# Y stage of the SSM branch: block-diagonal G staging replaced by per-group 64-row matmuls into two PSUM banks, double-buffered t0, earlier start

A Trainium2 kernel in Tile, reviewed for correctness before it was run.

## The reference

~~~python
import math
import jax, jax.numpy as jnp
from jax import lax
import numpy as np
D_MODEL = 2048
BATCH = 1
SEQ = 256
DEPTH = 2
CHUNK = 64
Q_BLOCK = 128
D_MIX = D_MODEL
D_ATT = D_MIX // 2
D_SSM = D_MIX - D_ATT
N_HEADS = 8
HEAD_DV = D_ATT // N_HEADS
HEAD_DK = HEAD_DV // 2
SSM_GROUP = 16
N_GROUPS = D_SSM // SSM_GROUP
STATE = 64
N_BUCKETS = 32
MAX_DISTANCE = 128
EPS = 1e-6
NEG_INF = -1e30
D_IN = 4 * D_ATT + 2 * D_SSM
kernel_name = "hybrid_diffattn_s5_parallel_heads"
def lambda_init_fn(layer_idx):
    return 0.8 - 0.6 * math.exp(-0.3 * layer_idx)
def rmsnorm(x, g):
    xf = x.astype(jnp.float32)
    y = xf * lax.rsqrt(jnp.mean(xf * xf, axis=-1, keepdims=True) + EPS)
    return (y * g.astype(jnp.float32)).astype(x.dtype)
def t5_bucket(rel):
    half = N_BUCKETS // 2
    max_exact = half // 2
    n = jnp.abs(rel)
    nf = jnp.maximum(n, 1).astype(jnp.float32)
    large = max_exact + (jnp.log(nf / max_exact) / math.log(MAX_DISTANCE / max_exact)
                         * (half - max_exact)).astype(jnp.int32)
    large = jnp.minimum(large, half - 1)
    return jnp.where(rel > 0, half, 0) + jnp.where(n < max_exact, n, large)
def diff_attention(q, k, v, lam, rel_bias):
    bsz, seq = q.shape[0], q.shape[1]
    scale = HEAD_DK ** -0.5
    k_pos = jnp.arange(seq, dtype=jnp.int32)
    k_chunk = k_pos // CHUNK
    table = rel_bias.astype(jnp.float32)
    def one_block(i):
        start = i * Q_BLOCK
        qb = lax.dynamic_slice_in_dim(q, start, Q_BLOCK, axis=1)
        q_pos = start + jnp.arange(Q_BLOCK, dtype=jnp.int32)
        logits = jnp.einsum("bqhmd,bkhmd->bmhqk", qb, k).astype(jnp.float32) * scale
        bias = jnp.transpose(table[t5_bucket(k_pos[None, :] - q_pos[:, None])], (2, 0, 1))
        allowed = k_chunk[None, :] <= (q_pos // CHUNK)[:, None]
        logits = jnp.where(allowed, logits + bias, NEG_INF)
        p = jax.nn.softmax(logits, axis=-1)
        w = p[:, 0] - lam * p[:, 1]
        return jnp.einsum("bhqk,bkhd->bqhd", w.astype(v.dtype), v)
    out = lax.map(one_block, jnp.arange(seq // Q_BLOCK, dtype=jnp.int32))
    return jnp.transpose(out, (1, 0, 2, 3, 4)).reshape(bsz, seq, N_HEADS, HEAD_DV)
def _diag_linear_combine(e1, e2):
    a1r, a1i, b1r, b1i = e1
    a2r, a2i, b2r, b2i = e2
    ar = a2r * a1r - a2i * a1i
    ai = a2r * a1i + a2i * a1r
    br = a2r * b1r - a2i * b1i + b2r
    bi = a2r * b1i + a2i * b1r + b2i
    return (ar, ai, br, bi)
def s5_ssm(u, a_re, a_im, log_dt, b_re, b_im, c_re, c_im, d_skip):
    f32 = jnp.float32
    bsz, seq = u.shape[0], u.shape[1]
    uf = u.astype(f32)
    ug = uf.reshape(bsz, seq, N_GROUPS, SSM_GROUP)
    a_re = a_re.astype(f32)
    a_im = a_im.astype(f32)
    b_re = b_re.astype(f32)
    b_im = b_im.astype(f32)
    dt = jnp.exp(log_dt.astype(f32))[:, None]
    mag = jnp.exp(dt * a_re)
    ab_re = mag * jnp.cos(dt * a_im)
    ab_im = mag * jnp.sin(dt * a_im)
    den = a_re * a_re + a_im * a_im
    nr = ab_re - 1.0
    cf_re = (nr * a_re + ab_im * a_im) / den
    cf_im = (ab_im * a_re - nr * a_im) / den
    bb_re = cf_re[..., None] * b_re - cf_im[..., None] * b_im
    bb_im = cf_re[..., None] * b_im + cf_im[..., None] * b_re
    bu_re = jnp.einsum("gpc,bsgc->bsgp", bb_re, ug)
    bu_im = jnp.einsum("gpc,bsgc->bsgp", bb_im, ug)
    at_re = jnp.broadcast_to(ab_re, (1, seq, N_GROUPS, STATE))
    at_im = jnp.broadcast_to(ab_im, (1, seq, N_GROUPS, STATE))
    _, _, h_re, h_im = lax.associative_scan(
        _diag_linear_combine, (at_re, at_im, bu_re, bu_im), axis=1)
    y = (jnp.einsum("gcp,bsgp->bsgc", c_re.astype(f32), h_re)
         - jnp.einsum("gcp,bsgp->bsgc", c_im.astype(f32), h_im))
    return y.reshape(bsz, seq, D_SSM) + d_skip.astype(f32) * uf
def setup_inputs(seed: int = 0) -> dict:
    key = jax.random.key(seed)
    ks = jax.random.split(key, 20)
    f32 = jnp.float32
    nrm = lambda k, shape, s: jax.random.normal(k, shape, f32) * s
    x = jax.random.normal(ks[0], (BATCH, SEQ, D_MODEL), f32)
    rel_bias = nrm(ks[1], (N_BUCKETS, N_HEADS), 0.1)
    pre_norm_g = 1.0 + nrm(ks[2], (DEPTH, D_MODEL), 0.02)
    post_norm_g = 1.0 + nrm(ks[3], (DEPTH, D_MODEL), 0.02)
    w_in = nrm(ks[4], (DEPTH, D_MODEL, D_IN), D_MODEL ** -0.5)
    lambda_q1 = nrm(ks[5], (DEPTH, HEAD_DK), 0.1)
    lambda_k1 = nrm(ks[6], (DEPTH, HEAD_DK), 0.1)
    lambda_q2 = nrm(ks[7], (DEPTH, HEAD_DK), 0.1)
    lambda_k2 = nrm(ks[8], (DEPTH, HEAD_DK), 0.1)
    subln_g = 1.0 + nrm(ks[9], (DEPTH, HEAD_DV), 0.02)
    ssm_a_re = -0.5 + nrm(ks[10], (DEPTH, N_GROUPS, STATE), 0.01)
    ssm_a_im = (math.pi * jnp.arange(STATE, dtype=f32))[None, None, :] + nrm(ks[11], (DEPTH, N_GROUPS, STATE), 0.01)
    ssm_log_dt = jax.random.uniform(ks[12], (DEPTH, N_GROUPS), f32, math.log(1e-3), math.log(1e-1))
    ssm_b_re = nrm(ks[13], (DEPTH, N_GROUPS, STATE, SSM_GROUP), (2 * SSM_GROUP) ** -0.5)
    ssm_b_im = nrm(ks[14], (DEPTH, N_GROUPS, STATE, SSM_GROUP), (2 * SSM_GROUP) ** -0.5)
    ssm_c_re = nrm(ks[15], (DEPTH, N_GROUPS, SSM_GROUP, STATE), (2 * STATE) ** -0.5)
    ssm_c_im = nrm(ks[16], (DEPTH, N_GROUPS, SSM_GROUP, STATE), (2 * STATE) ** -0.5)
    ssm_d = nrm(ks[17], (DEPTH, D_SSM), 1.0)
    w_glu = nrm(ks[18], (DEPTH, D_SSM, 2 * D_SSM), D_SSM ** -0.5)
    w_out = nrm(ks[19], (DEPTH, D_MIX, D_MODEL), D_MIX ** -0.5)
    return {"x": x, "rel_bias": rel_bias, "pre_norm_g": pre_norm_g, "post_norm_g": post_norm_g,
            "w_in": w_in, "lambda_q1": lambda_q1, "lambda_k1": lambda_k1,
            "lambda_q2": lambda_q2, "lambda_k2": lambda_k2, "subln_g": subln_g,
            "ssm_a_re": ssm_a_re, "ssm_a_im": ssm_a_im, "ssm_log_dt": ssm_log_dt,
            "ssm_b_re": ssm_b_re, "ssm_b_im": ssm_b_im, "ssm_c_re": ssm_c_re,
            "ssm_c_im": ssm_c_im, "ssm_d": ssm_d, "w_glu": w_glu, "w_out": w_out}
def reference(x, rel_bias, pre_norm_g, post_norm_g, w_in, lambda_q1, lambda_k1,
              lambda_q2, lambda_k2, subln_g, ssm_a_re, ssm_a_im, ssm_log_dt,
              ssm_b_re, ssm_b_im, ssm_c_re, ssm_c_im, ssm_d, w_glu, w_out):
    bsz, seq = x.shape[0], x.shape[1]
    split_at = [D_ATT, 2 * D_ATT, 3 * D_ATT, 4 * D_ATT, 4 * D_ATT + D_SSM]
    for l in range(DEPTH):
        h = rmsnorm(x, pre_norm_g[l])
        proj = jnp.einsum("bsd,de->bse", h, w_in[l])
        q, k, v, z_att, u, z_ssm = jnp.split(proj, split_at, axis=-1)
        lam_init = lambda_init_fn(l)
        lam = (jnp.exp(jnp.sum(lambda_q1[l].astype(jnp.float32) * lambda_k1[l].astype(jnp.float32)))
               - jnp.exp(jnp.sum(lambda_q2[l].astype(jnp.float32) * lambda_k2[l].astype(jnp.float32)))
               + lam_init)
        q = q.reshape(bsz, seq, N_HEADS, 2, HEAD_DK)
        k = k.reshape(bsz, seq, N_HEADS, 2, HEAD_DK)
        v = v.reshape(bsz, seq, N_HEADS, HEAD_DV)
        o_att = diff_attention(q, k, v, lam, rel_bias)
        o_att = rmsnorm(o_att, subln_g[l]) * (1.0 - lam_init)
        o_att = o_att.reshape(bsz, seq, D_ATT) * jax.nn.silu(z_att)
        y = s5_ssm(u, ssm_a_re[l], ssm_a_im[l], ssm_log_dt[l], ssm_b_re[l], ssm_b_im[l],
                   ssm_c_re[l], ssm_c_im[l], ssm_d[l]).astype(x.dtype)
        g = jnp.einsum("bsc,ce->bse", jax.nn.gelu(y), w_glu[l])
        g_val, g_gate = jnp.split(g, 2, axis=-1)
        o_ssm = g_val * jax.nn.sigmoid(g_gate) * jax.nn.silu(z_ssm)
        mix = jnp.einsum("bsc,cd->bsd", jnp.concatenate([o_att, o_ssm], axis=-1), w_out[l])
        x = x + rmsnorm(mix, post_norm_g[l])
    return x
_drawn_inputs = setup_inputs
def setup_inputs(seed=0):
    import zlib
    import numpy as np
    out = dict(_drawn_inputs(seed))
    spreads = {}
    factors = {'subln_g': 2.802,
     'ssm_a_re': 8.0,
     'ssm_b_re': 3.039,
     'ssm_b_im': 3.097,
     'ssm_c_re': 3.063,
     'ssm_c_im': 3.01}
    for name, (base, spread) in spreads.items():
        noise = np.random.default_rng([zlib.crc32(name.encode()), seed]).standard_normal(out[name].shape)
        drawn = base * np.exp(spread * noise) if base else spread * noise
        out[name] = __import__('jax').numpy.asarray(drawn.astype(out[name].dtype))
    for name, factor in factors.items():
        out[name] = (out[name] * factor).astype(out[name].dtype)
    return out
~~~

## The kernel before

This version passed the check below.

Parts that the change does not touch are left out, as marked.

~~~python
import math
from collections import deque
from contextlib import ExitStack
import concourse.bass as bass
import concourse.tile as tile
from concourse import mybir
from concourse._compat import with_exitstack
from concourse.masks import make_identity
F32 = mybir.dt.float32
F32R = mybir.dt.float32r
I32 = mybir.dt.int32
AF = mybir.ActivationFunctionType
ALU = mybir.AluOpType
AX = mybir.AxisListType
DEPTH = 2
D = 2048
HEADS = 8
NPAIR = 32
EPS = 1e-6
NK = 3.0 / 16.0
DK = math.sqrt(D)
NEG = -1e30
MAGIC = 12582912.0
SC = 70
Y0 = (81, 80)
GB = 2
W1 = 1
W2 = 6
PG = 1
CAP = 1500.0
RES = 0.0
SA = 51
SD = 2
SB = (75, 65)
SE = (2, 2)
PB = (80, 79)
PD = (1, 1)
F0 = 7
EB = 400
W3 = 4
WB = 1
LT = 6
LB = 2
SX = 144
NA = 2
TPS = ([(0, 1024), (1024, 1024)], [(0, 512), (512, 768), (1280, 768)])
WY = 2
UB = 1500
YS = (3, 3)
GELU_C = math.sqrt(2.0 / math.pi)
BUCKET_STARTS = [0, 1, 2, 3, 4, 5, 6, 7, 8, 12, 16, 23, 32, 46, 64, 91]
COL = {"q": 0, "k": 1024, "v": 2048, "za": 3072, "u": 4096, "zs": 5120}
@with_exitstack
def hybrid_trunk(ctx: ExitStack, tc, x, rel_bias, pre_norm_g, post_norm_g, w_in, lambda_q1, lambda_k1,
                 lambda_q2, lambda_k2, subln_g, ssm_a_re, ssm_a_im, ssm_log_dt, ssm_b_re, ssm_b_im,
                 ssm_c_re, ssm_c_im, ssm_d, w_glu, w_out, onehot, out):
    nc = tc.nc
    V, A, P, G, SY = nc.vector, nc.scalar, nc.tensor, nc.gpsimd, nc.sync
    cp = ctx.enter_context(tc.tile_pool(name="cp", bufs=1))
    rp = ctx.enter_context(tc.tile_pool(name="rp", bufs=1))
    wp = ctx.enter_context(tc.tile_pool(name="wp", bufs=5))
    sp = ctx.enter_context(tc.tile_pool(name="sp", bufs=3))
    tp = ctx.enter_context(tc.tile_pool(name="tp", bufs=3))
    t5 = ctx.enter_context(tc.tile_pool(name="t5", bufs=2))
    ty = ctx.enter_context(tc.tile_pool(name="ty", bufs=1))
    scp = ctx.enter_context(tc.tile_pool(name="sc", bufs=1))
    st = ctx.enter_context(tc.tile_pool(name="st", bufs=2))
    pa = ctx.enter_context(tc.tile_pool(name="pa", bufs=4, space=bass.MemoryType.PSUM))
    pb = ctx.enter_context(tc.tile_pool(name="pb", bufs=4, space=bass.MemoryType.PSUM))
    dp = ctx.enter_context(tc.tile_pool(name="dp", bufs=1, space=bass.MemoryType.DRAM))
    def R(i, name, dt=F32):
        return rp.tile([128, 2048], dt, tag=f"r{i}", name=name)
    def R56(name, dt=F32):
        return rp.tile([128, 4096], dt, tag="r56", name=name)
    def side(name):
        return pb.tile([128, 512], F32, tag="side", name=name)
    def acc(name):
        return pa.tile([128, 512], F32, tag="acc", name=name)
    def tmp(name):
        return tp.tile([128, 256], F32, tag="tmp", name=name)
    def tmp5(name):
        return t5.tile([128, 512], F32, tag="tmp5", name=name)
    load = [0.0]
    pload = [0.0]
    def tpose(o, i, idn):
        P.transpose(o, i, idn)
        pload[0] += 0.85 * i.shape[0]
    def cost(o):
        n = 1
# ... lines 90 to 92 left out
        return 68 + n / 0.96
    def mm4(o, l, r, start, stop):
        n, m = r.shape[-1], l.shape[-1]
        pload[0] += max(4 * n, 512) / 2.4 / (128 // max(m, 32)) * (1.0 if m > 64 else 1.7)
        mm(o, l, r, start, stop)
    def mm(o, l, r, start, stop):
        P.matmul(o, lhsT=l, rhs=r, start=start, stop=stop, skip_group_check=True)
    def joined(a, scale=1.0):
        s = tmp("join")
        act(s, a[:, 256:512], AF.Copy, scale=scale)
        stt(s, a[:, 0:256], scale, s, ALU.mult, ALU.add)
        return s
    def pmul(o, a, b):
        G.tensor_tensor(o, a, b, op=ALU.mult)
    def tt(o, a, b, op):
        V.tensor_tensor(o, a, b, op=op)
        return cost(o)
    def mul(o, a, b):
        return tt(o, a, b, ALU.mult)
    def stt(o, a, s, b, op0, op1):
        V.scalar_tensor_tensor(out=o, in0=a, scalar=s, in1=b, op0=op0, op1=op1)
        return cost(o)
    def ts(o, a, s1, s2, op0, op1=None):
        if op1 is None:
            V.tensor_scalar(o, a, s1, None, op0=op0)
        else:
            V.tensor_scalar(o, a, s1, s2, op0=op0, op1=op1)
        return cost(o)
    def act(o, i, f, **kw):
        A.activation(out=o, in_=i, func=f, **kw)
    ident = cp.tile([128, 128], F32, name="ident")
    ones = cp.tile([128, 128], F32, name="ones")
    eye16 = cp.tile([128, 16], F32, name="eye16")
    bias = cp.tile([128, HEADS, 256], F32, name="bias")
    prm = cp.tile([128, 50], F32, name="prm")
    apow = cp.tile([128, 2, 64, 4], F32, name="apow")
    a4s = cp.tile([128, 2, 64], F32, name="a4s")
    cf = cp.tile([128, 2, 64], F32, name="cf")
    nlam = cp.tile([128, 2], F32, name="nlam")
    rbc = cp.tile([128, 256], F32, name="rbc")
    rst = cp.tile([128, 2, 2], F32, name="rst")
    ssx = cp.tile([128, 2, 5], F32, name="ssx")
    sso = cp.tile([128, 2, 5], F32, name="sso")
    t0t = cp.tile([128, 8, 112], F32, name="t0t")
    t0 = cp.tile([128, 2, 4, 4, 32], F32, name="t0")
    tabs = dp.tile([128, 3072], F32, name="tabs")
    tab = dp.tile([8, 384], F32, name="tab")
    uds = dp.tile([128, 2048], F32, name="uds")
    xsave = dp.tile([256, D], F32, name="xsave")
    pre_g = [prm[:, 16 * l:16 * l + 16] for l in range(2)]
    dsk = [prm[:, 32 + 8 * l:40 + 8 * l] for l in range(2)]
    subg = [prm[:, 48 + l:49 + l] for l in range(2)]
    w_in_v = [w_in[l].rearrange("(k p) c -> p k c", p=128) for l in range(2)]
    w_glu_v = [w_glu[l].rearrange("(k p) c -> p k c", p=128) for l in range(2)]
    w_out_v = [w_out[l].rearrange("(k p) c -> p k c", p=128) for l in range(2)]
    chunks = []
    for l in range(DEPTH):
        chunks += [(l, "U4", n) for n in range(4)] + [(l, "u", b) for b in range(4, 8)]
        for seg in ("q", "k"):
            chunks += [(l, seg, b) for b in range(8)]
        for n in range(2):
            for seg in ("v", "za"):
                chunks += [(l, seg, 4 * n + j) for j in range(4)]
        for seg, n in (("zs", 8), ("glu", 8), ("out", 16)):
            chunks += [(l, seg, b) for b in range(n)]
    NCH = len(chunks)
    LAYER = NCH // DEPTH
    raw = {}
    split = {}
    def emit_dma(hs):
        if hs >= 2 * NCH:
            return
        l, seg, b = chunks[hs // 2]
        h = hs % 2
        t = wp.tile([128, 1024], F32, tag="raw", name="raw")
        raw[hs] = t
        if seg in ("u", "q", "k", "zs"):
            c0 = COL[seg] + 128 * b
            src = w_in_v[l][:, 8 * h:8 * h + 8, c0:c0 + 128]
        elif seg == "glu":
            c0 = 1024 * (1 - h) + 128 * b
            src = w_glu_v[l][:, :, c0:c0 + 128]
        elif seg == "U4":
            src = w_in_v[l][:, 4 * b + 2 * h:4 * b + 2 * h + 2, COL["u"]:COL["u"] + 512]
# ... lines 177 to 179 left out
        else:
            k0, c0 = 4 * (b % 4) + 2 * h, COL[seg] + 512 * (b // 4)
            src = w_in_v[l][:, k0:k0 + 2, c0:c0 + 512]
        tv = t.rearrange("p (k c) -> p k c", k=src.shape[1])
        if hs == 0:
            for kk in range(2):
                SY.dma_start(out=tv[:, kk], in_=src[:, kk])
        else:
            SY.dma_start(out=tv, in_=src)
    weave = deque()
    late = {}
    urgent = deque()
    def fill(budget, force=False):
        while (budget > 0 and weave) or (urgent and (force or budget > 0)):
            if urgent:
# ... lines 195 to 204 left out
    def emit_hi(hs, halves=False):
# ... lines 206 to 214 left out
        elif hs == 2 * LAYER - LB:
            hold = rp.tile([128, 2048], F32R, tag="U", name="hold")
            hi = hold[:, 0:1024]
            late[hs] = hold[:, 1024:2048]
        else:
            hi = sp.tile([128, 1024], F32R, tag="hi", name="hi")
        for p in range(1 + halves):
            c = slice(512 * p, 512 * p + 512) if halves else slice(0, 1024)
            act(hi[:, c], raw[hs][:, c], AF.Copy)
        split[hs] = (hi, None)
    def emit_lo(hs, budget, halves=False):
# ... lines 226 to 228 left out
        lo = late[hs] if hs in late else sp.tile([128, 1024], F32R, tag="lo", name="lo")
        hf = hi.bitcast(F32)
        if (weave and budget > 0) or urgent:
            budget = UB if urgent else budget
            fill(budget / 3)
            for p in range(2):
                c = slice(512 * p, 512 * p + 512)
                tt(lo[:, c], src[:, c], hf[:, c], ALU.subtract)
                fill(budget / 3)
        elif halves:
            for p in range(2):
                c = slice(512 * p, 512 * p + 512)
                tt(lo[:, c], src[:, c], hf[:, c], ALU.subtract)
        else:
            tt(lo, src, hf, ALU.subtract)
        split[hs] = (hi, lo)
    def newton_ops(o, v, n, i=0):
        y = st.tile([128, n], F32, tag=f"nwy{n}{i}", name="nwy")
        h = st.tile([128, n], F32, tag=f"nwh{n}{i}", name="nwh")
# ... lines 248 to 259 left out
    S = {}
# ... lines 261 to 278 left out
    def run_second():
        room = 4
        again = True
        while again:
            again = False
            for g in list(gens):
                if waiting.get(g, 9) <= room:
                    room -= waiting[g]
                    advance(g)
                    again = True
    def until(key):
        while key not in S:
            yield
# ... lines 292 to 430 left out
    def prep_gen(l, slots, w_first):
        K = f"{l}"
# ... lines 433 to 465 left out
        if l == 0:
            zb = rp.tile([128, 4096], F32, tag="big", name="zb")
# ... lines 468 to 479 left out
        for b in range(8):
            for a in range(2):
                for q in range(4):
                    m = 4 * b + q
                    mm4(ps[32 * q:32 * q + 32, 64 * b:64 * b + 64], cmv[:, m, a], zv[m // 16][:, a, m % 16],
                       a == 0, a == 1)
        yield
        act(t0t[:, :, 0:64], ps.rearrange("p (b q) -> p b q", b=8), AF.Copy)
        yield
        dd = tcn[:, 896:1024].rearrange("p (b c) -> p b c", b=8)
# ... lines 490 to 492 left out
        if not w_first:
            yield from until("g" + K)
        wi = []
        while l and not S["wfree"]:
            yield
        for b in range(8):
            if b % 4 == 0:
                wi.append(R(wslots[b // 4], "wi"))
            yield 1
            ps = side("psw")
            for pp in range(2):
                m = 4 * b + 2 * pp
# ... lines 505 to 507 left out
            yield
            psv = ps.rearrange("p (h a g q) -> p h a g q", h=2, a=2, g=2)
            wv = wi[b // 4].rearrange("p (b h r a q) -> p b h r a q", b=4, h=2, r=2, a=2)[:, b % 4]
            for r in range(2):
                for g in range(2):
                    act(wv[64 * g:64 * g + 64, :, r], psv[64 * r:64 * r + 64, :, :, g], AF.Copy)
            if l and b == WB - 1:
                for _ in range(WY):
# ... lines 516 to 520 left out
    def z_ops(l, bv, zt, tcn):
        cfl = [cf[:, a, 32 * l:32 * l + 32] for a in range(2)]
        apl = [apow[:, a, 32 * l:32 * l + 32, :] for a in range(2)]
        for hf in range(2):
            zv = zt[hf].rearrange("p (a m e c) -> p a m e c", a=2, m=16, e=4)
            zl = zv[:, :, :, 3]
            ms = slice(16 * hf, 16 * hf + 16)
            br, bi = bv[:, 0, ms], bv[:, 1, ms]
            cr = cfl[0][:, ms].unsqueeze(2).to_broadcast([128, 16, 16])
# ... lines 530 to 547 left out
    def g_ops(l, ccv, tcn, gslots):
# ... lines 549 to 552 left out
        for hf in range(2):
            gc = R(gslots[hf], "gc")
            gv = gc.rearrange("p (m a e c) -> p m a e c", m=16, a=2, e=4)
            ms = slice(16 * hf, 16 * hf + 16)
            cc = [ccv[:, a, ms].unsqueeze(2).to_broadcast([128, 16, 4, 16]) for a in range(2)]
            ap = [apl[a][:, ms].unsqueeze(3).to_broadcast([128, 16, 4, 16]) for a in range(2)]
# ... lines 559 to 564 left out
            yield stt(gv[:, :, 1], gv[:, :, 1], -1.0, tg, ALU.mult, ALU.subtract)
            gs.append(gc)
        S[f"gc{l}"] = gs
        S[f"g{l}"] = True
    def build(l, m):
        xt = S["xt"]
        pss = [side("psx")]
        pss.append(side("psx") if m == 0 else pss[0])
        for t in range(2):
            for i in range(2):
                k = 2 * m + i
                tpose(pss[i][:, 256 * i + 128 * t:256 * i + 128 * t + 128], xt[t][:, 128 * k:128 * k + 128], ident)
        for i in range(2):
            k = 2 * m + i
            act(S["hthi"][:, k], pss[i][:, 256 * i:256 * i + 256], AF.Copy, scale=pre_g[l][:, k:k + 1])
        for i in range(2):
            k = 2 * m + i
            stt(S["htlo"][:, k], pss[i][:, 256 * i:256 * i + 256], pre_g[l][:, k:k + 1],
                S["hthi"].bitcast(F32)[:, k], ALU.mult, ALU.subtract)
    def rstd_gen(l):
        xt = S["xt"]
        for n in range(4):
            for t in range(2):
                j = tmp5("junk")
                act(j, xt[t][:, 512 * n:512 * n + 512], AF.Square, accum_out=ssx[:, t, n:n + 1])
            yield
        dg = tmp("dg")
        def ops():
            v = st.tile([128, 2], F32, tag="nv", name="nv")
            V.tensor_reduce(out=v, in_=ssx, axis=AX.X, op=ALU.add)
            yield 70
            yield from newton_ops(rst[:, 0], v, 2)
            yield ts(rst[:, 1], rst[:, 0], -0.5 * NK * DK, None, ALU.mult)
            yield ts(rst[:, 0], rst[:, 0], -NK * DK, None, ALU.mult)
# ... lines 599 to 601 left out
        urgent.append(ops())
        yield from until(f"rst{l}")
        yield 1
        ps = side("psr")
        mm4(ps[:, 0:256], ones, dg, True, True)
        act(rbc, ps[:, 0:256], AF.Copy)
        S[f"rbc{l}"] = True
        yield
    def u_store(b0):
        cut = lambda t: t.rearrange("p (m b c) -> p m (b c)", m=4, b=8)[:, :, 64 * b0:64 * b0 + 256]
        SY.dma_start(out=cut(uds), in_=cut(S["u"]))
    def u_load(b0):
        src = uds.rearrange("(q g n) (m r) -> g m n q r", q=4, g=2, m=4)
        dst = S["U"].rearrange("p (q b) c -> p q (b c)", q=4)
        c = slice(64 * b0, 64 * b0 + 256)
        for g in range(2):
            for m in range(4):
                r = 64 * g + 16 * m
                SY.dma_start(out=dst[r:r + 16, :, c], in_=src[g, m, :, :, c])
    def s_gen(l):
        yield from until(f"wi{l}")
        H = rp.tile([128, 2, NPAIR, 64], F32, tag="big", name="H")
        S["H"] = H
        G.memset(H[:, :, :, 0:1], 0.0)
        U = S["U"]
        for b in range(8):
            while b >= 4 and not S["u2"]:
                yield
            yield 1
            ps = side("pss")
            wi = S[f"wi{l}"][b // 4]
            for q in range(4):
                for a in range(2):
                    for g in range(2):
                        rows = slice(64 * g, 64 * g + 64)
                        c = 256 * a + 64 * q
                        mm4(ps[rows, c:c + 64], wi[rows, b % 4, 2 * q + a], U[rows, 8 * q + b], True, True)
            yield
            psv = ps.rearrange("p (a q c) -> p a q c", a=2, q=4)
            act(H[:, :, 4 * b:4 * b + 4, 1:64], psv[:, :, :, 0:63], AF.Copy)
        yield
        weave.append(scan_ops(l))
    def scan_ops(l):
        H = S["H"]
        ar = apow[:, 0, 32 * l:32 * l + 32, 3].unsqueeze(1).to_broadcast([128, 2, 32])
        ai = a4s[:, :, 32 * l:32 * l + 32]
        for s in range(2, 64):
            t1 = scp.tile([128, 2, 32], F32, tag="sc1", name="sc1")
            t2 = scp.tile([128, 2, 32], F32, tag="sc2", name="sc2")
            yield mul(t1, H[:, :, :, s - 1], ar) + SC
            yield mul(t2, H[:, ::-1, :, s - 1], ai)
            yield tt(t1, t1, H[:, :, :, s], ALU.add) + SC
            yield tt(H[:, :, :, s], t1, t2, ALU.add) + SC
        S[f"h{l}"] = True
    def y_gen(l, j):
        if j >= GB:
            yield from until(f"ym{l}{j - GB}")
        if j == 1:
            yield from until(f"att{l}7")
        if j < GB:
            S[f"G{j % GB}"] = R((0, 2)[j], "gm")
            G.memset(S[f"G{j % GB}"], 0.0)
        H, U, gm = S["H"], S["U"], S[f"G{j % GB}"]
        for k in range(2):
            b = 2 * j + k
            gc = S[f"gc{l}"][b // 4].rearrange("p (m c) -> p m c", c=16)[:, 32 * (b % 4):32 * (b % 4) + 32]
            gmv = gm[:, 1024 * k:1024 * k + 1024].rearrange("p (m c) -> p m c", c=32)
            act(gmv[0:64, :, 0:16], gc[0:64], AF.Copy)
            G.tensor_copy(gmv[64:128, :, 16:32], gc[64:128])
        yield 2
        pw = []
        for k in range(2):
            pw.append(side("psu"))
            for i in range(4):
                tpose(pw[k][0:64, 128 * i:128 * i + 128], t0t[:, 2 * j + k, 48 - 16 * i:112 - 16 * i], ident)
        yield
        for k in range(2):
            psv = pw[k].rearrange("p (i q g c) -> p i q g c", i=4, g=2, c=16)
            tv = t0[:, k].rearrange("p q i c -> p i q c")
            for g in range(2):
                act(tv[64 * g:64 * g + 64, :, :, 16 * g:16 * g + 16], psv[0:64, :, :, g], AF.Copy)
        yield
        yield from until(f"h{l}")
        yield 1
        py = side("psy")
        for q in range(4):
            for a in range(3):
                for k in range(2):
                    b = 2 * j + k
                    po = py[64 * k:64 * k + 64, 128 * q:128 * q + 128]
                    if a < 2:
                        c = 1024 * k + 256 * q + 128 * a
                        mm4(po, H[:, a, 4 * b + q], gm[:, c:c + 128], a == 0, False)
                    else:
                        mm4(po, U[:, 8 * q + b], t0[:, k, q].rearrange("p i c -> p (i c)"), False, True)
        S[f"ym{l}{j}"] = True
        yield
        yt = ty.tile([128, 1024], F32, tag="y", name="y")
        y, sq = yt[:, 0:512], yt[:, 512:1024]
        pv = py.rearrange("p (q i c) -> p i q c", q=4, i=4)
        cut = lambda t: t.rearrange("p (i q c) -> p i q c", q=4, i=4)
        act(cut(y), pv, AF.Copy)
        act(cut(sq), pv, AF.Square, scale=math.sqrt(0.044715))
        stt(sq, sq, 1.0, y, ALU.add, ALU.mult)
        yield
        act(sq, sq, AF.Tanh, scale=GELU_C)
        stt(y, sq, 1.0, y, ALU.add, ALU.mult)
        if j == 0:
            S["gg"] = R56("gg", F32R)
        yield
        yield 1
        pg = side("psg")
        for i in range(4):
            tpose(pg[:, 128 * i:128 * i + 128], y[:, 128 * i:128 * i + 128], ident)
        yield
        hv, lv = (S["gg"].rearrange("p (b s c i) -> p s i b c", b=8, s=2, i=4)[:, s, :, 2 * j:2 * j + 2] for s in range(2))
        yv = pg.rearrange("p (i b c) -> p i b c", i=4, b=2)
        act(hv, yv, AF.Copy)
        tt(lv, yv, hv.bitcast(F32), ALU.subtract)
        S[f"y{l}{j}"] = True
    BLK = (slice(256, 384), slice(0, 256))
    def soft_gen(l, h):
        q, k = S["q"], S["k"]
        if h == 0:
            S["att"] = R(2, "att")
            S["as"] = st.tile([128, 3, 16], F32, tag="as", name="as")
        w_ = S["att"][:, 384 * (h % 4):384 * (h % 4) + 384]
        e_ = S["att"][:, 1536:1920]
        s1 = S["as"]
        yield 2
        lg = [side("lga"), side("lgb")]
        for o, t in ((0, 1), (256, 0)):
            n = 128 * t + 128
            for m in range(2):
                rows = slice(64 * m, 64 * m + 64)
                mm4(lg[m][:, o:o + n], q[rows, 256 * h + 128 * t:256 * h + 128 * t + 128], k[rows, 256 * h:256 * h + n], True, True)
        yield
        mx = st.tile([128, 4], F32, tag="mx", name="mx")
        sm = st.tile([128, 4], F32, tag="sm", name="sm")
        for m, p in enumerate((w_, e_)):
            for b, bb in enumerate((slice(128, 256), slice(0, 256))):
                V.tensor_tensor_reduce(out=p[:, BLK[b]], in0=lg[m][:, BLK[b]], in1=bias[:, h, bb], op0=ALU.add,
                                       op1=ALU.min, scale=-1.0, scalar=3e38, accum_out=mx[:, 2 * m + b:2 * m + b + 1])
                cost(p[:, BLK[b]])
        for m, p in enumerate((w_, e_)):
            for b in range(2):
                j = 2 * m + b
                act(p[:, BLK[b]], p[:, BLK[b]], AF.Exp, scale=-1.0, bias=mx[:, j:j + 1], accum_out=sm[:, j:j + 1])
        yield
        rc = s1[:, 0:2, 2 * h:2 * h + 2]
        V.reciprocal(out=rc, in_=sm.rearrange("p (m b) -> p m b", m=2))
        load[0] += 72
        cc = st.tile([128, 2], F32, tag="cc", name="cc")
# ... lines 755 to 758 left out
    def pv_gen(l, h):
        yield from until(f"w{l}{h}")
        v, za, s1 = S["v"], S["za"], S["as"]
        w_ = S["att"][:, 384 * (h % 4):384 * (h % 4) + 384]
        yield 1
        ps = side("pwt")
        for j in range(3):
            tpose(ps[:, 128 * j:128 * j + 128], w_[:, 128 * j:128 * j + 128], ident)
        yield
        wt = scp.tile([128, 384], F32, tag="wt", name="wt")
        act(wt, ps[:, 0:384], AF.Copy)
        yield 1
        po = side("po")
        vv = v.rearrange("p (t c) -> p t c", t=2)[:, :, 128 * h:128 * h + 128]
        mm4(po[:, 0:128], wt[:, 256:384], vv[:, 0], True, True)
        mm4(po[:, 128:256], wt[:, 0:128], vv[:, 0], True, False)
        mm4(po[:, 128:256], wt[:, 128:256], vv[:, 1], False, True)
        yield
        for b in range(2):
            j = tmp("junk")
            act(j[:, 0:128], po[:, 128 * b:128 * b + 128], AF.Square, accum_out=s1[:, 2, 2 * h + b:2 * h + b + 1])
        zv = za.rearrange("p (t c) -> p t c", t=2)[:, :, 128 * h:128 * h + 128]
        mul(zv, zv, po[:, 0:256].rearrange("p (t c) -> p t c", t=2))
        S[f"att{l}{h}"] = True
        if h % 4 == 3:
            w = slice(2 * (h - 3), 2 * (h - 3) + 8)
            sc = st.tile([128, 8], F32, tag=f"scal{h // 4}", name="scal")
            lam_init = 0.8 - 0.6 * math.exp(-0.3 * l)
            def ops():
                a = st.tile([128, 8], F32, tag="a8", name="a8")
                yield mul(a, s1[:, 2, w], s1[:, 0, w])
                yield stt(a, a, 1.0 / 128, s1[:, 0, w], ALU.mult, ALU.mult)
                yield ts(a, a, EPS, None, ALU.add)
                yield from newton_ops(sc, a, 8)
                yield stt(sc, sc, -NK * (1.0 - lam_init), s1[:, 0, w], ALU.mult, ALU.mult)
                yield mul(sc.rearrange("p (h t) -> p h t", t=2), sc.rearrange("p (h t) -> p h t", t=2),
# ... lines 795 to 798 left out
    def attfin_gen(l, h):
        yield from until(f"scal{l}{h // 4}")
        sc = S[f"scal{l}{h // 4}"]
        za = S["za"]
        for t in range(2):
            c = slice(1024 * t + 128 * h, 1024 * t + 128 * h + 128)
            act(za[:, c], za[:, c], AF.Copy, scale=sc[:, 2 * (h % 4) + t:2 * (h % 4) + t + 1])
        yield
        yield 1
        ps = side("psf")
        for t in range(2):
            tpose(ps[:, 128 * t:128 * t + 128], za[:, 1024 * t + 128 * h:1024 * t + 128 * h + 128], ident)
        yield
        act(S["mxhi"][:, h], ps[:, 0:256], AF.Copy, scale=subg[l])
        stt(S["mxlo"][:, h], ps[:, 0:256], subg[l], S["mxhi"].bitcast(F32)[:, h], ALU.mult, ALU.subtract)
        yield
    def evac(l, seg, b, ac):
        if seg in ("U4", "u"):
            yield from until(f"rbc{l}")
            for j, a in enumerate(ac):
                bb = j if seg == "U4" else b
# ... lines 820 to 823 left out
        elif seg == "v":
            for t in range(2):
                c0 = 1024 * t + 512 * (b // 4)
                act(S["v"][:, c0:c0 + 512], ac[t], AF.Copy, scale=rst[:, 0, t:t + 1])
        elif seg == "za":
            th = []
            for t in range(2):
                th.append(tmp5("th"))
                act(th[t], ac[t], AF.Tanh, scale=rst[:, 1, t:t + 1])
            yield
            for t in range(2):
                c0 = 1024 * t + 512 * (b // 4)
                stt(S["za"][:, c0:c0 + 512], th[t], 1.0, ac[t], ALU.add, ALU.mult)
        elif seg == "zs":
            z = tmp("z")
            th = tmp("thz")
            pmul(z, joined(ac[0]), rbc)
            act(th, z, AF.Tanh, scale=0.5)
            yield
            stt(S["zs"][:, 256 * b:256 * b + 256], th, 1.0, z, ALU.add, ALU.mult)
        elif seg == "glu":
            th = tmp("thg")
            act(th, joined(ac[0]), AF.Tanh, scale=0.25)
            val = joined(ac[1])
            yield
            stt(th, th, 1.0, S["zs"][:, 256 * b:256 * b + 256], ALU.add, ALU.mult)
            stt(th, val, 0.125, th, ALU.mult, ALU.mult)
            act(S["mxhi"][:, 8 + b], th, AF.Copy)
            yield
            tt(S["mxlo"][:, 8 + b], th, S["mxhi"].bitcast(F32)[:, 8 + b], ALU.subtract)
        elif seg == "out":
            n = b // 4
            for t in range(2):
                j = tmp5("junk")
                act(j, ac[t], AF.Square, accum_out=sso[:, t, n:n + 1])
            if n == 3:
                for t in range(2):
                    act(S["mg"][:, t, 1536:2048], ac[t], AF.Copy, scale=-NK * DK)
                return
            for t in range(2):
                stt(S["mg"][:, t, 512 * n:512 * n + 512], ac[t], -NK * DK, S["pg"][:, 512 * n:512 * n + 512], ALU.mult, ALU.mult)
        yield
    def main(hs, only=None):
# ... lines 867 to 869 left out
        if seg == "U4":
# ... lines 871 to 874 left out
            def first(kk, j):
                k = 4 * b + 2 * h + kk
                o, c = S["acc"][j], slice(128 * j, 128 * j + 128)
                if k < 2:
                    mm(o[:, 0:256], hv[:, kk, c], S["hthi"][:, k], k == 0, False)
                    mm(o[:, 0:256], hv[:, kk, c], S["htlo"][:, k], False, False)
                else:
                    mm(o, hv[:, kk, c], S["ht"][:, k], False, False)
            def rest(kk, j):
                k = 4 * b + 2 * h + kk
                mm(S["acc"][j][:, 0:256], lv[:, kk, 128 * j:128 * j + 128], S["hthi"][:, k], False, k == 15)
            if b == 3 and h == 1:
                for j in range(4):
# ... lines 888 to 896 left out
        elif seg in ("u", "q", "k", "zs"):
            if h == 0:
                S["acc"] = [side("acu") if i % LAYER == 4 else acc("ac")]
            o = S["acc"][0]
            hv = hi.rearrange("p (k c) -> p k c", k=8)
            lv = lo.rearrange("p (k c) -> p k c", k=8)
            for kk in range(8):
                mm(o, hv[:, kk], S["ht"][:, 8 * h + kk], h + kk == 0, False)
            for kk in range(8):
                mm(o[:, 0:256], lv[:, kk], S["hthi"][:, 8 * h + kk], False, h == 1 and kk == 7)
            done = h == 1
        elif seg == "glu":
# ... lines 909 to 915 left out
            for k in range(8):
                mm(o, hv[:, k], S["gg"][:, 512 * k:512 * k + 512], k == 0, False)
            for k in range(8):
                mm(o[:, 0:256], lv[:, k], gg[:, k, 0], False, k == 7)
            done = h == 1
        else:
# ... lines 922 to 927 left out
            if only is not None:
                done = False
                order = ((0, only), (1, only))
            else:
                order = ((0, 0), (1, 0), (0, 1), (1, 1)) if done else ((0, 0), (0, 1), (1, 0), (1, 1))
            for g in (order[0:2], order[2:4]):
                for rest in (False, True):
                    for kk, t in g:
                        k = 4 * (b % 4) + 2 * h + kk
                        o = S["acc"][t]
                        c = slice(128 * t, 128 * t + 128)
                        if rest:
                            mm(o, ah[:, k, c], lv[:, kk], False, k == 15)
                        else:
                            mm(o, ah[:, k, c], hv[:, kk], k == 0, False)
                            mm(o, al[:, k, c], hv[:, kk], False, False)
        if done:
            S["done"] = evac(l, seg, b, S["acc"])
    def norm_ops(t):
        v = st.tile([128, 1], F32, tag=f"nv{t}", name="nv")
        V.tensor_reduce(out=v, in_=sso[:, t], axis=AX.X, op=ALU.add)
        yield
        yield from newton_ops(S["rs2"][:, t:t + 1], v, 1, t)
    def rowend(t):
        j = tmp5("junk")
        act(j, S["acc"][t], AF.Square, accum_out=sso[:, t, 3:4])
        act(S["mg"][:, t, 1536:2048], S["acc"][t], AF.Copy, scale=-NK * DK)
        for _ in norm_ops(t):
            pass
# ... lines 957 to 959 left out
    def add_ops(l, t, pieces, store):
        xt, mg = S["xt"], S["mg"]
        for c0, n in pieces:
            c = slice(c0, c0 + n)
            stt(xt[t][:, c], mg[:, t, c], S["rs2"][:, t:t + 1], xt[t][:, c], ALU.mult, ALU.add)
            if store:
# ... lines 966 to 972 left out
    def hooks(l, s):
# ... lines 974 to 985 left out
        if s == 96:
            mx = rp.tile([128, 2, 16, 256], F32R, tag="ht", name="mx")
# ... lines 988 to 991 left out
        if s == 112:
            S["mg"] = rp.tile([128, 2, D], F32, tag="big", name="mg")
        if s == 96 and l + 1 < DEPTH:
            S["prep"] = prep_gen(l + 1, (8, (8, 2), (4, 3)), False)
            at(cur[0], S["prep"])
        if s == 124:
# ... lines 998 to 1001 left out
        if s == 11:
            S["U"] = rp.tile([128, NPAIR, 64], F32, tag="U", name="U")
# ... lines 1004 to 1011 left out
        S["wfree"] = l > 0
        for h in range(8):
            if s == (SA + SD * h if h < 4 else SB[l] + SE[l] * (h - 4)):
                at(cur[0], soft_gen(l, h))
            if s == (63 + h if h < 4 else PB[l] + PD[l] * (h - 4)):
                at(cur[0], pv_gen(l, h))
        for j in range(4):
            if s == Y0[l] + YS[l] * j:
                at(cur[0], y_gen(l, j))
        for h in range(8):
            if s == 96 + h:
                at(cur[0], attfin_gen(l, h))
    def warm(n):
        w = acc("warm")
        for _ in range(n):
            mm(w[:, 0:128], ones, ones, True, True)
    cur = [0]
    BUDS = (2250.0, 2200.0)
    with tc.manual_schedule():
        V.memset(ones, 1.0)
        make_identity(nc, ident)
        V.memset(ssx[:, :, 4:5], EPS * D)
        V.memset(sso[:, :, 4:5], EPS * D)
        S["xt"] = [R(0, "xt0"), R(1, "xt1")]
        def load_x(n):
            for t in range(2):
                SY.dma_start(out=S["xt"][t][:, 512 * n:512 * n + 512], in_=x[0, 128 * t:128 * t + 128, 512 * n:512 * n + 512])
        act(cf[:, 0, 0:2], ones[:, 0:2], AF.Tanh)
        load_params()
        load_x(0)
        emit_dma(0)
        emit_dma(1)
        load_x(1)
        emit_dma(2)
        load_x(2)
        emit_dma(3)
        emit_dma(4)
        load_x(3)
        G.memset(t0t, 0.0)
        G.memset(t0, 0.0)
        warm(6)
        ps = side("psg")
        P.transpose(ps[:, 0:32], S["pt"][0:32, 0:128], ident[0:32, 0:32])
        act(prm[:, 0:32], ps[:, 0:32], AF.Copy)
        warm(W1)
        at(PG, params_gen())
        at(2, prep_gen(0, (3, (1, 7), (4, 8)), True))
        S["done"] = None
        bal = 0.0
        for hs in range(2 * NCH):
            cur[0] = hs
            i, h = divmod(hs, 2)
            l, s = divmod(hs, 2 * LAYER)
            load[0] = pload[0] = 0.0
            if s == 0:
                if S["done"] is not None:
                    for _ in S["done"]:
                        pass
                    S["done"] = None
                if l:
                    S["rs2"] = st.tile([128, 2], F32, tag="rs2", name="rs2")
                    rowend(0)
                    for _ in add_ops(l - 1, 0, [(0, 512)], False):
                        pass
                    for q in range(hs - LB, hs):
                        main(q, 1)
                S["ht"] = rp.tile([128, 16, 2, 256], F32R, tag="ht", name="ht")
                S["hthi"], S["htlo"] = S["ht"][:, :, 0], S["ht"][:, :, 1]
                if l:
                    S["wfree"] = True
                    for _ in range(NA):
                        advance(S["prep"])
                    warm(W3)
                    rowend(1)
                    for _ in add_ops(l - 1, 1, [(0, 256), (256, 256)], False):
                        pass
                build(l, 0)
                if not l:
                    emit_hi(0, True)
# ... lines 1091 to 1114 left out
            run_first(hs)
            bal = min(bal, CAP) + BUDS[l] + pload[0] - load[0] - 1130
            load[0] = 0.0
            emit_lo(hs + 2, 0 if s >= SX else min(bal, EB) if s < F0 else bal - RES)
            bal -= max(0.0, load[0] - 1130)
            held = hs in late or 2 * LAYER - LB <= hs < 2 * LAYER
            main(hs, 0 if held else None)
            pload[0] = 0.0
            run_second()
            bal += pload[0]
            if s < 6:
                build(l, s + 2)
        S["rs2"] = st.tile([128, 2], F32, tag="rs2", name="rs2")
# ... lines 1128 to 1136 left out
_INS = ["x", "rel_bias", "pre_norm_g", "post_norm_g", "w_in", "lambda_q1", "lambda_k1", "lambda_q2", "lambda_k2",
        "subln_g", "ssm_a_re", "ssm_a_im", "ssm_log_dt", "ssm_b_re", "ssm_b_im", "ssm_c_re", "ssm_c_im", "ssm_d",
        "w_glu", "w_out"]
_OUTS = [((1, 256, 2048), "float32")]
# ... lines 1141 to 1148 left out
def kernel(**inputs):
    import numpy as _np
    import concourse.bacc as _bacc
    import concourse.tile as _tile
    from concourse import mybir as _mybir
    from concourse.bass_utils import run_bass_kernel_spmd as _run
    nc = _bacc.Bacc("TRN2", target_bir_lowering=False, num_devices=1)
    arrays, args = {}, []
    for name in _INS:
        a = _np.ascontiguousarray(inputs[name])
        arrays[f"in_{name}_dram"] = a
        args.append(nc.dram_tensor(f"in_{name}_dram", a.shape, _mybir.dt.from_np(a.dtype), kind="ExternalInput").ap())
    a = _onehot(_np)
    arrays["in_onehot_dram"] = a
    args.append(nc.dram_tensor("in_onehot_dram", a.shape, _mybir.dt.from_np(a.dtype), kind="ExternalInput").ap())
    for i, (shape, dtype) in enumerate(_OUTS):
        dt = _mybir.dt.from_np(_np.dtype(dtype))
        args.append(nc.dram_tensor(f"out_{i}_dram", shape, dt, kind="ExternalOutput").ap())
# ... lines 1167 to 1171 left out
~~~

## The change

The old y stage copied the compact output coefficients `gc` into a zero-padded block-diagonal tile, so one 128-row matmul served both groups of a pair and half of each product was zeros. The change feeds `gc` straight to TensorE as 64-row by 64-column matmuls, one per group half, each half accumulating in its own PSUM tile. `t0` loses its zero padding and uses the space for two buffers indexed by `j % 2`. With the staging tiles in `r0` and `r2` gone, the stage no longer waits for attention to finish and starts at step 78 in both layers.

~~~diff
--- before.py
+++ after.py
@@ -21,10 +21,9 @@
 DK = math.sqrt(D)
 NEG = -1e30
 MAGIC = 12582912.0
 SC = 70
-Y0 = (81, 80)
-GB = 2
+Y0 = (78, 78)
 W1 = 1
 W2 = 6
 PG = 1
 CAP = 1500.0
@@ -133,9 +132,9 @@
     rst = cp.tile([128, 2, 2], F32, name="rst")
     ssx = cp.tile([128, 2, 5], F32, name="ssx")
     sso = cp.tile([128, 2, 5], F32, name="sso")
     t0t = cp.tile([128, 8, 112], F32, name="t0t")
-    t0 = cp.tile([128, 2, 4, 4, 32], F32, name="t0")
+    t0 = cp.tile([128, 2, 2, 4, 4, 16], F32, name="t0")
     tabs = dp.tile([128, 3072], F32, name="tabs")
     tab = dp.tile([8, 384], F32, name="tab")
     uds = dp.tile([128, 2048], F32, name="uds")
     xsave = dp.tile([256, D], F32, name="xsave")
@@ -653,56 +652,49 @@
             yield tt(t1, t1, H[:, :, :, s], ALU.add) + SC
             yield tt(H[:, :, :, s], t1, t2, ALU.add) + SC
         S[f"h{l}"] = True
     def y_gen(l, j):
-        if j >= GB:
-            yield from until(f"ym{l}{j - GB}")
-        if j == 1:
-            yield from until(f"att{l}7")
-        if j < GB:
-            S[f"G{j % GB}"] = R((0, 2)[j], "gm")
-            G.memset(S[f"G{j % GB}"], 0.0)
-        H, U, gm = S["H"], S["U"], S[f"G{j % GB}"]
-        for k in range(2):
-            b = 2 * j + k
-            gc = S[f"gc{l}"][b // 4].rearrange("p (m c) -> p m c", c=16)[:, 32 * (b % 4):32 * (b % 4) + 32]
-            gmv = gm[:, 1024 * k:1024 * k + 1024].rearrange("p (m c) -> p m c", c=32)
-            act(gmv[0:64, :, 0:16], gc[0:64], AF.Copy)
-            G.tensor_copy(gmv[64:128, :, 16:32], gc[64:128])
+        H, U = S["H"], S["U"]
+        gc = S[f"gc{l}"][j // 2].rearrange("p (k q a c) -> p k q a c", k=4, q=4, a=2)[:, 2 * (j % 2):2 * (j % 2) + 2]
         yield 2
         pw = []
         for k in range(2):
             pw.append(side("psu"))
             for i in range(4):
                 tpose(pw[k][0:64, 128 * i:128 * i + 128], t0t[:, 2 * j + k, 48 - 16 * i:112 - 16 * i], ident)
         yield
+        if j > 1:
+            yield from until(f"ym{l}{j - 2}")
         for k in range(2):
             psv = pw[k].rearrange("p (i q g c) -> p i q g c", i=4, g=2, c=16)
-            tv = t0[:, k].rearrange("p q i c -> p i q c")
+            tv = t0[:, j % 2, k].rearrange("p q i c -> p i q c")
             for g in range(2):
-                act(tv[64 * g:64 * g + 64, :, :, 16 * g:16 * g + 16], psv[0:64, :, :, g], AF.Copy)
+                act(tv[64 * g:64 * g + 64], psv[0:64, :, :, g], AF.Copy)
         yield
         yield from until(f"h{l}")
-        yield 1
-        py = side("psy")
+        yield 2
+        py = [side("psy"), side("psz")]
         for q in range(4):
             for a in range(3):
                 for k in range(2):
                     b = 2 * j + k
-                    po = py[64 * k:64 * k + 64, 128 * q:128 * q + 128]
-                    if a < 2:
-                        c = 1024 * k + 256 * q + 128 * a
-                        mm4(po, H[:, a, 4 * b + q], gm[:, c:c + 128], a == 0, False)
-                    else:
-                        mm4(po, U[:, 8 * q + b], t0[:, k, q].rearrange("p i c -> p (i c)"), False, True)
+                    for g in range(2):
+                        rows = slice(64 * g, 64 * g + 64)
+                        po = py[g][64 * k:64 * k + 64, 64 * q:64 * q + 64]
+                        if a < 2:
+                            mm(po, H[rows, a, 4 * b + q], gc[rows, k, q, a], a == 0, False)
+                        else:
+                            mm(po, U[rows, 8 * q + b], t0[rows, j % 2, k, q].rearrange("p i c -> p (i c)"), False, True)
+                        pload[0] += 45
         S[f"ym{l}{j}"] = True
         yield
         yt = ty.tile([128, 1024], F32, tag="y", name="y")
         y, sq = yt[:, 0:512], yt[:, 512:1024]
-        pv = py.rearrange("p (q i c) -> p i q c", q=4, i=4)
-        cut = lambda t: t.rearrange("p (i q c) -> p i q c", q=4, i=4)
-        act(cut(y), pv, AF.Copy)
-        act(cut(sq), pv, AF.Square, scale=math.sqrt(0.044715))
+        for g in range(2):
+            pv = py[g][:, 0:256].rearrange("p (q i c) -> p i q c", q=4, i=4)
+            cut = lambda t: t.rearrange("p (i q g c) -> p i q g c", q=4, i=4, g=2)[:, :, :, g]
+            act(cut(y), pv, AF.Copy)
+            act(cut(sq), pv, AF.Square, scale=math.sqrt(0.044715))
         stt(sq, sq, 1.0, y, ALU.add, ALU.mult)
         yield
         act(sq, sq, AF.Tanh, scale=GELU_C)
         stt(y, sq, 1.0, y, ALU.add, ALU.mult)
@@ -1047,9 +1039,8 @@
         emit_dma(3)
         emit_dma(4)
         load_x(3)
         G.memset(t0t, 0.0)
-        G.memset(t0, 0.0)
         warm(6)
         ps = side("psg")
         P.transpose(ps[:, 0:32], S["pt"][0:32, 0:128], ident[0:32, 0:32])
         act(prm[:, 0:32], ps[:, 0:32], AF.Copy)
~~~

## The check

The check is the build for the chip, then a run in the instruction-level simulator with its race detector on. The run must end, and the outputs must be finite and agree with the reference within bounds. The ways it can end:

A. it passes
B. a data race: two accesses to the same memory (SBUF, PSUM or DRAM) that nothing orders, a PSUM bank conflict among them
C. a semaphore race: a wait that different increments can meet, or an increment or clear that is not ordered with a wait and can change what the wait sees
D. deadlock or hang: instructions wait on each other for ever, whether the build finds the cycle, the simulator stops, or the run times out
E. NaN or inf turns up in an output or on the way
F. wrong values: finite, but they differ from the reference by more than the check allows
G. a read of memory that was never written or still holds another tile's data, or an access out of bounds
H. the build refuses the kernel: no space, an operand or instruction that the hardware rules do not allow, or a check of the builder such as low-precision accumulation
I. the chip stops the program with an error

## The review, before the run

**Side-slot and `yt` deadlock (highest risk).** `side` has four slots, and `run_second` hands out `room = 4` per step. The new code takes two `pw` tiles and may then hold them through `yield from until(f"ym{l}{j - 2}")`. If j=2 and j=3 both held theirs, `py` of j=0 could get no slot. The `pw` readers would in turn wait on that `py`, which closes a cycle.

`yt` has one slot (`ty`, bufs=1). If the scan ended so late that j=0 and j=1 left `until(f"h{l}")` in the same step, ACT would queue the second `act(cut(y), pv, ...)` ahead of the first tanh and never free the slot.

Layer 0, if the scan is done by about step 80:
- j=0: `pw` 78, `t0` copies 79, `py` 80, gelu 81–82, `pg` 83.
- j=1: `pv_gen` and `soft_gen` use all four places at 81, so `pw` 82, `py` 84, `yt` written 85, after the transpose at 83.
- j=2: `pw` 85, `t0` copies 86 with `ym00` long set, `py` 87.
- j=3: `pw` 88, `py` 90, `pg` 93, finished 94, before GLU reads `gg` at 96.

Layer 1 puts `py` of j=0 at 80 and of j=1 at 83, which is also clean. Trouble needs the scan to end near step 83 or later. The scan is 62 steps of about 750 ns, or 46 µs, against about 1.1 µs of fill per step plus PE credit, less the VectorE work charged in that step. An end in the seventies is plausible, but the omitted lines do not prove it.

**PSUM accumulation.** The order is q, a, k, g. The open groups sit in `py[g]` on partitions 64k to 64k+63, which are four disjoint bank and quadrant sets. All three `a` terms finish before the next q issues its start flag. By the Trainium skill's PSUM page, a start flag clears bits over the whole bank in the written quadrants, and here only finished groups lose them.

**Row tiles.** Two row tiles of one tiling mode writing one bank and quadrant at the same time would collide, according to the same page. Row half g writes only `py[g]`, so that cannot occur. Both operands start at partition 64g and the output at 64k, all legal tile positions. `s_gen` already uses 64×64 fp32 tiles.

**Indices of gc.** `g_ops` writes columns as (m a e c). The new view (k q a c) with c=64 gives m = 4·(b%4)+q. With b = 2j+k, b//4 = j//2 and b%4 = 2(j%2)+k, as the slice takes. Columns are (e, c16), and the output cut (i q g c) restores the old order.

**t0.** Its size stays at 1024 floats. Every element of `t0[rows, j % 2, k, q]` is written by the two copies per k, so the removed memset is not missed. The `ym` wait puts the overwrite after the j−2 matmuls in code order, and Tile adds the semaphore. j=0 and j=1 use different buffers.

**Lifetime of gc.** It is now read until `py` of j=3, about step 90, instead of until the staging copies. The next visible owner of `r8` is `prep_gen(l + 1, (8, (8, 2), (4, 3)), False)` at step 96. The other `gc` slots, `r4` and in layer 1 `r3`, are rewritten no earlier than that step. Dropping the tiles in `r0` and `r2` only removes claims on those slots.

**Uninitialised reads.** `py[g][:, 0:256]` is fully covered by two k and four q, and columns 256 and above are never read. Both halves of `y` and `sq` are written before the `stt`.

**Numerics.** The removed products were exact zeros, and everything stays fp32.

**Operand rules.** The ACT patterns have three free dims, as before. All matmul operands are contiguous runs of 64.

Least trust: the start steps `Y0 = (78, 78)` against the end of `scan_ops`, together with `pw` held across the `ym` wait.

A 0.77, B 0.02, C 0.01, D 0.12, E 0.01, F 0.02, G 0.02, H 0.02, I 0.01.

Forecast: A.

## The result

The version deadlocked.

~~~text
DeadlockException: Deadlock detected!
Tile raw_3628 (needed by I-3629, InstDMACopy from kernel.py::187) is waiting for a slot of tag 'raw' (without tag= or offset=, a tile's tag is its name) of pool 'wp' (bufs=5); all of that tag's slots are held by raw_3270, raw_3316, raw_3392, raw_3442, raw_3579.
Tile y_3590 (needed by I-3591, InstActivation from kernel.py::121) is waiting for a slot of tag 'y' (without tag= or offset=, a tile's tag is its name) of pool 'ty' (bufs=1); all of that tag's slots are held by y_3584.
Tile psu_3623 (needed by I-3624, InstMatmult from kernel.py::85) is waiting for a slot of tag 'side' of pool 'pb' (bufs=4); all of that tag's slots are held by po_3614, psu_3618, psy_3529, psz_3530.
If the tiles on a line above must be live at the same time, raise bufs= for their tag or give some of them another tag.
  line 1158, in kernel: with _tile.TileContext(nc) as tc:
~~~

## The repair

A later version passed the same check. Against the failing version:

~~~diff
--- before.py
+++ after.py
@@ -649,34 +649,34 @@
             t2 = scp.tile([128, 2, 32], F32, tag="sc2", name="sc2")
             yield mul(t1, H[:, :, :, s - 1], ar) + SC
             yield mul(t2, H[:, ::-1, :, s - 1], ai)
             yield tt(t1, t1, H[:, :, :, s], ALU.add) + SC
             yield tt(H[:, :, :, s], t1, t2, ALU.add) + SC
         S[f"h{l}"] = True
     def y_gen(l, j):
         H, U = S["H"], S["U"]
         gc = S[f"gc{l}"][j // 2].rearrange("p (k q a c) -> p k q a c", k=4, q=4, a=2)[:, 2 * (j % 2):2 * (j % 2) + 2]
+        if j > 1:
+            yield from until(f"ym{l}{j - 2}")
         yield 2
         pw = []
         for k in range(2):
             pw.append(side("psu"))
             for i in range(4):
                 tpose(pw[k][0:64, 128 * i:128 * i + 128], t0t[:, 2 * j + k, 48 - 16 * i:112 - 16 * i], ident)
         yield
-        if j > 1:
-            yield from until(f"ym{l}{j - 2}")
         for k in range(2):
             psv = pw[k].rearrange("p (i q g c) -> p i q g c", i=4, g=2, c=16)
             tv = t0[:, j % 2, k].rearrange("p q i c -> p i q c")
             for g in range(2):
                 act(tv[64 * g:64 * g + 64], psv[0:64, :, :, g], AF.Copy)
         yield
-        yield from until(f"h{l}")
+        yield from until(f"yt{l}{j - 1}" if j else f"h{l}")
         yield 2
         py = [side("psy"), side("psz")]
         for q in range(4):
             for a in range(3):
                 for k in range(2):
                     b = 2 * j + k
                     for g in range(2):
                         rows = slice(64 * g, 64 * g + 64)
                         po = py[g][64 * k:64 * k + 64, 64 * q:64 * q + 64]
@@ -694,19 +694,19 @@
             cut = lambda t: t.rearrange("p (i q g c) -> p i q g c", q=4, i=4, g=2)[:, :, :, g]
             act(cut(y), pv, AF.Copy)
             act(cut(sq), pv, AF.Square, scale=math.sqrt(0.044715))
         stt(sq, sq, 1.0, y, ALU.add, ALU.mult)
         yield
         act(sq, sq, AF.Tanh, scale=GELU_C)
         stt(y, sq, 1.0, y, ALU.add, ALU.mult)
         if j == 0:
             S["gg"] = R56("gg", F32R)
-        yield
+        S[f"yt{l}{j}"] = True
         yield 1
         pg = side("psg")
         for i in range(4):
             tpose(pg[:, 128 * i:128 * i + 128], y[:, 128 * i:128 * i + 128], ident)
         yield
         hv, lv = (S["gg"].rearrange("p (b s c i) -> p s i b c", b=8, s=2, i=4)[:, s, :, 2 * j:2 * j + 2] for s in range(2))
         yv = pg.rearrange("p (i b c) -> p i b c", i=4, b=2)
         act(hv, yv, AF.Copy)
         tt(lv, yv, hv.bitcast(F32), ALU.subtract)
~~~

## Which parts matter

Each of these was run through the same check:

- the repair without its part at lines 658 to 658 (from `yield 2`) of the failing version: passed the check
- the repair without its part at lines 665 to 666 (from `if j > 1:`) of the failing version: passed the check
- only the part of the repair at lines 673 to 673 (from `yield from until(f"h{l}")`) of the failing version: was refused by the build ("AssertionError:  /   line 1159, in kernel: hybrid_trunk(tc, *args) /   line 1112, in hybrid_trunk: main(hs, 0 if held else None)")
- the repair without its part at lines 703 to 703 (from `yield`) of the failing version: was refused by the build ("AssertionError:  /   line 1159, in kernel: hybrid_trunk(tc, *args) /   line 1112, in hybrid_trunk: main(hs, 0 if held else None)")
- only the part of the repair at lines 658 to 658 (from `yield 2`) of the failing version: deadlocked, as before
- only the part of the repair at lines 665 to 666 (from `if j > 1:`) of the failing version: deadlocked, as before

## Why

The fault is one slot for `yt = ty.tile([128, 1024], F32, tag="y", name="y")` (pool `ty`, `bufs=1`), with no line that keeps one `y_gen` from evacuating before the previous one has used its `y`. All generators were released by the same `yield from until(f"h{l}")`.

**The order, counted from the numbers.** `y_3584` is followed by four ACT copies and squares (3585 to 3588) and one `stt` (3589). `y_3590` comes next, and its first write is I-3591, an activation. So one `y_gen` ran its evacuation segment up to the `yield`, and a second ran the same segment directly after it. The first one's `act(sq, sq, AF.Tanh, scale=GELU_C)` lies behind that `yield`, so in code order it comes after I-3591.

In code order, then, the holder `y_3584` is first, the waiter I-3591 second, and the holder's remaining uses (tanh, `stt`, transposes) third. I-3591 waits for the slot. The slot waits for the tanh, and the tanh is behind I-3591 on ACT. This reading takes `tc.manual_schedule()` to keep each engine in code order. The deadlock itself fits that, because an ACT free to run the tanh first would not be stuck.

**How two came level.** `psy_3529` and `psz_3530` are followed by exactly 48 matmuls (4·3·2·2, numbers 3531 to 3578), then `raw_3579`. This pair is still held, so it belongs to the second generator. The first one's pair has been released. Two requests of `yield 2` fit in `room = 4`, so both products can be emitted in one step.

**The other two lines follow from this.**
- `psu_3623` is the second `pw` tile of a later `y_gen`: `psu_3618` plus four transposes is 3622. Its holders came earlier. `psy_3529` and `psz_3530` wait to be read by I-3591 and its successors. `po_3614` and `psu_3618` have ACT readers queued after I-3591.
- `raw_3628` comes last. The five older `raw` tiles are read by ACT copies and VectorE subtracts. VectorE also stalls, at the second generator's `stt`.

**What exposed it.** The earlier version had the same single `y` slot. There `if j == 1: yield from until(f"att{l}7")` held j=1 back, and the stage began at 81 and 80. The change removed that wait and moved the start to 78. Which of the two mattered was not run.

**The repair.** The cure is a pair: `yield from until(f"yt{l}{j - 1}" if j else f"h{l}")`, with `S[f"yt{l}{j}"] = True` in place of the plain `yield`. The products of j, and so its first write to `y`, now come after the tanh and `stt` of j-1 in code order. That removes the cycle through the tanh whenever the scan ends, so for that cycle it is a cure and not a silencing. The transposes of j-1 still come after the flag; that they precede the next write to `y` rests on the order in which `run_second` serves its generators. Without the part that sets the flag, or with the waiting line alone, the build stops on an `AssertionError` in `main`. No `yt` flag is ever set there, so every j above 0 is parked.

The moved `ym` wait is not what cured the deadlock. Either of its parts alone still deadlocked, and the repair without either one passed. One of those passing runs has no `ym` wait at all. The wait still states in code that `t0[:, j % 2]` is overwritten only after the j-2 matmuls.

**Not settled.** The message does not name the layer or the j values; j=0 and j=1 with `pw` of j=2 fit best. Also open is whether the late scan or a lack of `side` places held the first generator back. The `yt` pair with no other part, and `bufs=2` for `ty`, were not run.

## On a chip

Nothing reached a chip, since the build found the cycle. The Trainium skill's PSUM page says that ScalarE's queue is strict FIFO, so the same instruction order with a semaphore wait for the slot would hang there too. That is inference from the code and that page; no run on a chip is shown.

## The review in hindsight

The review named the cause and chose another letter. It wrote that if "j=0 and j=1 left `until(f"h{l}")` in the same step, ACT would queue the second `act(cut(y), pv, ...)` ahead of the first tanh and never free the slot", and gave D 0.12.

The step that went wrong was to rest the forecast on "An end in the seventies is plausible, but the omitted lines do not prove it." The review worked out about 46 µs for the scan but had no step at which the scan starts. It also did not mention that the scan enters `weave` at the end of `s_gen`. A timeline beginning "if the scan is done by about step 80" then stood in for an ordering.

The code showed what was missing. No flag set after the tanh was waited on by the next j, and the diff deleted `yield from until(f"att{l}7")`, the line that had held j=1 back. The review did not weigh what else that wait had been doing.

Its other suspicion, `pw` held across the `ym` wait, was not the cause: adding that wait ahead of `pw` did not stop the deadlock, and removing it did not either.

## What to carry to other kernels

When a change deletes a wait because its first purpose is gone, list what else that wait kept apart, above all users of a pool with `bufs=1`. Where several generators are released by one shared flag, assume they run the same segment back to back, and look for the line that puts the holder's last use on the engine's queue before the next one's first write. A timing estimate does not close that question. The passing version has a flag set after the holder's tanh and `stt` and waited on by the next user, and the wait without the flag failed. Check also the holder's uses that come after such a flag, here the transposes.
